# A change to a kernel

A Trainium2 kernel in Tile for eight cores. Each change is traced through the code before it is run; then its result is given, and at the end why.

## The inputs

From the reference program:

~~~python
D_MODEL = 2048
BATCH = 1
SEQ = 256
DEPTH = 1
HEAD_DIM = 64
MOBA_HEADS = 16
MOBA_BLOCK = 256
MOBA_TOPK = 3
MOBA_Q_CHUNK = 128
SWA_Q_HEADS = 16
SWA_KV_HEADS = 4
SWA_WINDOW = 128
SWA_BLOCK = 128
N_GROUPS = 4
EXPERTS_PER_GROUP = 8
N_EXPERTS = N_GROUPS * EXPERTS_PER_GROUP
EXPERT_TOP_K = 2
D_EXPERT = D_MODEL // 4
MOE_BLOCK = 128
RMS_EPS = 1e-6
MOBA_W = MOBA_HEADS * HEAD_DIM
SWA_Q_W = SWA_Q_HEADS * HEAD_DIM
SWA_KV_W = SWA_KV_HEADS * HEAD_DIM
IN_SIZES = [MOBA_W, MOBA_W, MOBA_W, SWA_Q_W, SWA_KV_W, SWA_KV_W, D_MODEL, D_MODEL]
IN_COLS = sum(IN_SIZES)
kernel_name = "hybrid_moba_swa_sink_hiermoe_block"
_drawn_inputs = setup_float32
def setup_float32(seed: int = 0) -> dict:
    key = jax.random.key(0)
    ks = jax.random.split(key, 20)
    L, D = DEPTH, D_MODEL
    f32 = jnp.float32
    nrm = lambda k, shape, fan_in: jax.random.normal(k, shape, f32) * fan_in ** -0.5
    gain = lambda k: 1.0 + 0.05 * jax.random.normal(k, (L, D), f32)
    return {
        "x": jax.random.normal(ks[0], (BATCH, SEQ, D), f32),
        "c": jax.random.normal(ks[1], (BATCH, D), f32),
        "w_ada": 0.5 * nrm(ks[2], (L, D, 6 * D), D),
        "b_ada": 0.02 * jax.random.normal(ks[3], (L, 6 * D), f32),
        "g_pre_mix": gain(ks[4]),
        "g_post_mix": gain(ks[5]),
        "w_in": nrm(ks[6], (L, D, IN_COLS), D),
        "swa_sinks": 0.5 * jax.random.normal(ks[7], (L, SWA_Q_HEADS), f32),
        "w_o_moba": nrm(ks[8], (L, MOBA_W, D), MOBA_W),
        "w_o_swa": nrm(ks[9], (L, SWA_Q_W, D), SWA_Q_W),
        "w_out": nrm(ks[10], (L, D, D), D),
        "g_pre_ffn": gain(ks[11]),
        "g_post_ffn": gain(ks[12]),
        "w_router_group": nrm(ks[13], (L, D, N_GROUPS), D),
        "b_router_group": 0.01 * jax.random.normal(ks[14], (L, N_GROUPS), f32),
        "w_router_expert": nrm(ks[15], (L, D, N_EXPERTS), D),
        "b_router_expert": 0.01 * jax.random.normal(ks[16], (L, N_EXPERTS), f32),
        "w_gate": nrm(ks[17], (L, N_EXPERTS, D, D_EXPERT), D),
        "w_up": nrm(ks[18], (L, N_EXPERTS, D, D_EXPERT), D),
        "w_down": nrm(ks[19], (L, N_EXPERTS, D_EXPERT, D), D_EXPERT),
    }
def setup_float32(seed=0):
    import zlib
    import numpy as np
    out = dict(_drawn_inputs(seed))
    spreads = {}
    factors = {'g_post_ffn': 4.168}
    for name, (base, spread) in spreads.items():
        noise = np.random.default_rng([zlib.crc32(name.encode()), seed]).standard_normal(out[name].shape)
        drawn = base * np.exp(spread * noise) if base else spread * noise
        out[name] = __import__('jax').numpy.asarray(drawn.astype(out[name].dtype))
    for name, factor in factors.items():
        out[name] = (out[name] * factor).astype(out[name].dtype)
    return out
def setup_inputs():
    return {k: jnp.asarray(v).astype(jnp.bfloat16) for k, v in setup_float32(0).items()}
~~~

## The kernel

This version passes the check below. Parts that the changes do not touch are left out, as marked.

~~~python
import ml_dtypes
import numpy as np
from concourse import mybir
import concourse.bass as bass
from concourse.libnrt import PhysicalAddress, get_dma_mask_from_physical, logical_to_physical_core_id
CORES = ("core_a", "core_b", "hbm")
G = [list(range(8))]
EPS = 1e-6
CAP = 64
NW = 14
DEPTH = 4
CHUNKS = ((0, 512), (512, 512), (1024, 512), (1536, 256), (1792, 256))
def input_shard_spec():
    return {
        "w_o_moba": (None, None, CORES),
        "w_o_swa": (None, None, CORES),
        "w_out": (None, CORES, None),
        "w_router_group": (None, CORES, None),
        "w_router_expert": (None, CORES, None),
        "w_gate": (None, CORES, None, None),
        "w_up": (None, CORES, None, None),
        "w_down": (None, CORES, None, None),
    }
def _tables():
    exp = np.zeros((8, 2, 128))
    for r in range(8):
        exp[r, r % 2, (r // 2) * 32:(r // 2) * 32 + 32] = 1
    c32 = exp.reshape(8, 256).astype(np.float32)
    heads = np.zeros((8, 8), np.float32)
    sl = 2.0 ** (-8.0 * np.arange(1, 17) / 16.0)
    for r in range(8):
        heads[r, :4] = sl[4 * (r % 4):4 * (r % 4) + 4]
        heads[r, 4:] = -1e30 if r < 4 else 0.0
    return c32, heads
def kernel(tc, ins, outs):
    nc = tc.nc
    f16, f32, bf = mybir.dt.float16, mybir.dt.float32, mybir.dt.bfloat16
    Act, Alu, AX = mybir.ActivationFunctionType, mybir.AluOpType, mybir.AxisListType
    V, S, PE, SP = nc.vector, nc.scalar, nc.tensor, nc.sync
    c32_np, heads_np = _tables()
    c32_d = nc.inline_tensor(c32_np, name="c32tab")
    heads_d = nc.inline_tensor(heads_np, name="headtab")
    with tc.sbuf_pool(name="w", bufs=NW) as wp, tc.sbuf_pool(name="a", bufs=1) as ap_, \
            tc.sbuf_pool(name="one", bufs=1) as one, tc.psum_pool(name="ps", bufs=1) as pp:
        oall = one.tile([128, 8, 512], f16, name="oall")
        d1 = one.tile([128, 2, 2048], f16, name="d1")
        H = one.tile([128, 2, 2048], f16, name="H")
        mod1 = one.tile([8, 2, 256], f32, name="mod1")
        mod2 = one.tile([8, 4, 256], f32, name="mod2")
        wrall = one.tile([128, 8, 72], bf, name="wrall")
        wmy = one.tile([128, 2, 4], f32, name="wmy")
        shared = [t[:] for t in (oall, d1, H, mod1, mod2, wrall, wmy)]
        with tc.collective(replica_groups=G, shared_outs=shared, sems=19) as cc, tc.manual_schedule():
            _body(tc, ins, outs, cc, wp, ap_, one, pp, oall, d1, H, mod1, mod2, wrall, wmy, c32_d, heads_d)
def _body(tc, ins, outs, cc, wp, ap_, one, pp, oall, d1, H, mod1, mod2, wrall, wmy, c32_d, heads_d):
    nc = tc.nc
    f16, f32, bf = mybir.dt.float16, mybir.dt.float32, mybir.dt.bfloat16
    Act, Alu, AX = mybir.ActivationFunctionType, mybir.AluOpType, mybir.AxisListType
    V, S, PE, SP, GP = nc.vector, nc.scalar, nc.tensor, nc.sync, nc.gpsimd
    early = tc.sbuf_pool(name="early", bufs=1)
    ep = early.__enter__()
    cur = [ep]
    def wt(shape, dt=bf):
        return wp.tile(shape, dt, tag="w", name="wtile")
    def at(shape, dt):
        return ap_.tile(shape, dt, tag="a", name="atile")
    BUFS = {"A": 4, "B": 2, "C": 1, "R": 1}
    def bank(tag, shape=(128, 512), dt=f32):
        return pp.tile(list(shape), dt, tag=tag, name="bank" + tag, bufs=BUFS[tag])
    sem_no = [0]
    def bcast(out_ap, in_ap, pattern, kw="repeat", sizes=None):
        sem = cc.sems[sem_no[0]]
        sem_no[0] += 1
        inc = cc.remote_dma_broadcast_einops(out_ap, in_ap, remote_sem=sem, sizes=sizes, **{kw: pattern})
        cc.wait_inc(sem, inc, acquire=[out_ap])
    chain = []
    def wdma(out, in_, bound=True):
        i = SP.dma_start(out=out, in_=in_)
        if bound:
            if len(chain) >= DEPTH:
                tc.add_manual_dep(i.ins, chain[-DEPTH].ins.name, mybir.DependencyInfo(mybir.DependencyClass.Sync, mybir.DependencyReason.DATA), reason="bound the weight DMAs in flight")
            chain.append(i)
    crow = one.tile([16, 128], bf, name="crow")
    x = wt([128, 2, 2048])
    xv = ins["x"][0].rearrange("(j p) f -> p j f", p=128)
    wdma(x[:, 0, :], xv[:, 0, :], False)
    SP.dma_start(out=crow[:], in_=ins["c"][0].rearrange("(t p) -> t p", p=128))
    wdma(x[:, 1, :], xv[:, 1, :], False)
    expand_t = one.tile([8, 256], f32, name="expand")
    expand = expand_t[:].rearrange("p (h m) -> p h m", h=2)
    psp = SP.partition_id()
    pve = V.partition_id()
    hi_sp, hi_ve = psp // 4, pve // 4
    wada = []
    def load_ada(c, bound=True):
        t = wt([128, 16, 256])
        for hf in range(4):
            wdma(t[:, 4 * hf:4 * hf + 4, :], ins["w_ada"][0, hf * 512:hf * 512 + 512, bass.ds(psp * 256 + c * 2048, 256)].rearrange("(t p) f -> p t f", p=128), bound)
        wada.append(t)
    bada = ep.tile([1, 2, 256], bf, name="bada")
    bada2 = ep.tile([8, 128], bf, name="bada2")
    grow = one.tile([8, 4, 256], bf, name="grow")
    wrs = one.tile([128, 2, 36], bf, name="wrs")
    rb = one.tile([32, 36], bf, name="rb")
    heads = one.tile([128, 8], f32, name="heads")
    sinkb = one.tile([128, 4], bf, name="sinkb")
    ksel = ep.tile([128, 4, 128], f16, name="ksel")
    xmy = one.tile([128, 512], bf, name="xmy")
    def load_grow(i, n):
        SP.dma_start(out=grow[:, i, :], in_=ins[n][0].rearrange("(r f) -> r f", r=8))
    load_ada(0, False)
    SP.dma_start(out=bada[:], in_=ins["b_ada"][:, 0:4096].rearrange("o (c f) -> o c f", c=2)[:, :, bass.ds(psp * 256, 256)])
    load_grow(0, "g_pre_mix")
    load_ada(1, False)
    smalls = [
        lambda: SP.dma_start(out=heads[:], in_=heads_d[bass.ds(psp, 1), :].broadcast_to([128, 8])),
        lambda: SP.dma_start(out=sinkb[:], in_=ins["swa_sinks"][0:1, bass.ds((psp & 3) * 4, 4)].broadcast_to([128, 4])),
        lambda: load_grow(1, "g_post_mix"),
        lambda: load_grow(2, "g_pre_ffn"),
        lambda: load_grow(3, "g_post_ffn"),
        lambda: SP.dma_start(out=wrs[:, :, 0:4], in_=ins["w_router_group"][0].rearrange("(t p) e -> p t e", p=128)),
        lambda: SP.dma_start(out=wrs[:, :, 4:36], in_=ins["w_router_expert"][0].rearrange("(t p) e -> p t e", p=128)),
        lambda: SP.dma_start(out=rb[:, 0:4], in_=ins["b_router_group"][0:1, :].broadcast_to([32, 4])),
        lambda: SP.dma_start(out=rb[:, 4:36], in_=ins["b_router_expert"][0:1, :].broadcast_to([32, 32])),
        lambda: SP.dma_start(out=expand_t[:], in_=c32_d[:, :]),
        lambda: SP.dma_start(out=bada2[:], in_=ins["b_ada"][0, 4096:12288].rearrange("(c f) -> c f", c=4)[:, bass.ds(psp * 256, 256)].rearrange("c (b f) -> c b f", b=2)),
    ]
    def load_in(off):
        t = wt([128, 16, 256])
        for hf in range(4):
            wdma(t[:, 4 * hf:4 * hf + 4, :], ins["w_in"][0, hf * 512:hf * 512 + 512, bass.ds(off, 256)].rearrange("(t p) f -> p t f", p=128))
            if smalls:
                smalls.pop(0)()
        return t
    low3 = ((1 - hi_sp) * 3) & psp
    wk = load_in(low3 * 256 + hi_sp * 3072 + 1024)
    wq = load_in((psp & 3) * 256 + hi_sp * 3072)
    wv = load_in(low3 * 256 + hi_sp * 2304 + 2048)
    mhalf = one.tile([128, 1], f32, name="mhalf")
    GP.memset(mhalf[:], -0.5)
    warm = one.tile([128, 1], f32, name="warm")
    S.activation(warm[:], mhalf[:], Act.Tanh)
    ones16 = one.tile([128, 128], f16, name="ones16")
    GP.memset(ones16[:], 1.0)
    ident = one.tile([128, 128], f16, name="ident")
    ident16 = ident[:]
    GP.affine_select(out=ident16, in_=ones16[:], pattern=[[-1, 128]], compare_op=Alu.is_equal, fill=0.0, base=0, channel_multiplier=1)
    dist = ep.tile([128, 384], f32, name="dist")
    far = ep.tile([128, 128], f32, name="far")
    upper_t = one.tile([128, 128], f16, name="upper")
    upper = upper_t[:]
    iota_t = one.tile([128, CAP], f16, name="iota")
    iota = iota_t[:]
    extra = one.tile([128, 2, 2048], f16, name="extra")
    def more_tables():
        GP.iota(dist[:, 0:128], [[1, 128]], base=0, channel_multiplier=-1, allow_small_or_imprecise_dtypes=True)
        GP.iota(dist[:, 128:384], [[1, 256]], base=-128, channel_multiplier=-1, allow_small_or_imprecise_dtypes=True)
        for c0 in (0, 256):
            GP.affine_select(out=dist[:, c0:c0 + 128], in_=dist[:, c0:c0 + 128], pattern=[[-1, 128]], compare_op=Alu.is_ge, fill=-1e30, base=0, channel_multiplier=1)
        GP.affine_select(out=far[:], in_=ones16[:], pattern=[[-1, 128]], compare_op=Alu.is_ge, fill=0.0, base=0, channel_multiplier=1)
        GP.affine_select(out=upper, in_=ones16[:], pattern=[[1, 128]], compare_op=Alu.is_gt, fill=0.0, base=0, channel_multiplier=-1)
        GP.iota(iota, [[1, CAP]], base=1, channel_multiplier=0, allow_small_or_imprecise_dtypes=True)
    def rstd_of(ss, rows, name, between=None):
        r = cur[0].tile([rows, 1], f32, name=name, bufs=2)
        V.tensor_scalar(out=r[:], in0=ss, scalar1=1.0 / 2048.0, scalar2=EPS, op0=Alu.mult, op1=Alu.add)
        r2 = cur[0].tile([rows, 1], f32, name=name + "p", bufs=2)
        GP.tensor_tensor(out=r2[:], in0=r[:], in1=mhalf[0:rows, :], op=Alu.pow)
        if between:
            between()
        return r2
    ctan = ep.tile([16, 128], f32, name="ctan")
    S.activation(ctan[:], crow[:], Act.Tanh, scale=0.5)
    csil = ep.tile([16, 128], f16, name="csil")
    V.scalar_tensor_tensor(out=csil[:], in0=ctan[:], scalar=1.0, in1=crow[:], op0=Alu.add, op1=Alu.mult)
    ctp = bank("B", (128, 16), f16)
    PE.transpose(ctp[:], csil[:], ident16[0:16, 0:16])
    condT = ep.tile([128, 16], f16, name="condT")
    V.tensor_scalar(out=condT[:], in0=ctp[:], scalar1=0.5, scalar2=None, op0=Alu.mult)
    xn = wt([128, 2, 2048], f16)
    xnT = wt([128, 16, 256], f16)
    hT = wt([128, 16, 256], f16)
    row1 = ep.tile([1, 2, 256], f32, name="row1")
    def mod_row(c):
        ps = bank("R", (1, 256))
        PE.matmul(ps[:], ones16[0:1, 0:1], bada[:, c, :], start=True, stop=False)
        for t in range(16):
            PE.matmul(ps[:], condT[:, t:t + 1], wada[c][:, t, :], start=False, stop=(t == 15))
        return ps
    for j in range(2):
        ss = ep.tile([128, 1], f32, name="ssx", bufs=2)
        S.activation(xn[:, j, :], x[:, j, :], Act.Square, accum_out=ss[:])
        r = rstd_of(ss[:], 128, "rsx")
        V.tensor_scalar(out=xn[:, j, :], in0=x[:, j, :], scalar1=r[:], scalar2=None, op0=Alu.mult)
    def xtrans(j):
        for g in range(2):
            tp = bank("B", (128, 8, 128), f16)
            for i in range(8):
                t = 8 * g + i
                PE.transpose(tp[:, i, :], xn[:, j, t * 128:(t + 1) * 128], ident16)
            (S.copy if g else V.tensor_copy)(xnT[:, 8 * g:8 * g + 8, j * 128:(j + 1) * 128], tp[:])
    ident32 = one.tile([128, 128], f32, name="ident32")
    GP.tensor_copy(ident32[:], ident16)
    more_tables()
    xtrans(0)
# ... lines 205 to 207 left out
    mine = ep.tile([128, 32], f16, name="mine")
    V.tensor_copy(mine[:], ident16[:, bass.ds((pve & 3) * 32, 32)])
    xhalf = at([128, 2048], bf)
    V.tensor_copy(xhalf[:], x[:, bass.ds(hi_ve, 1), :].rearrange("p o f -> p (o f)"))
    xps = bank("A")
    for q in range(4):
        PE.matmul(xps[q * 32:q * 32 + 32, :], mine[:], xhalf[:, q * 512:q * 512 + 512], start=True, stop=True, tile_position=(0, q * 32))
    S.copy(xmy[:], xps[:])
    rps = mod_row(1)
    V.tensor_copy(row1[:, 1, :], rps[:])
    bcast(mod1[:].rearrange("r c f -> r (c f)"), row1[:].rearrange("o c f -> o (c f)"), "R p f -> S (R p) f")
    sel = one.tile([128, 2, 32], f16, name="sel")
    GP.memset(sel[:], 0.0)
    bm = one.tile([128, 128], f32, name="bm")
    with nc.allow_low_precision("sums of one 1 and zeros"):
        for j in range(2):
            V.reduce_sum(out=sel[:, j, 16 * j:16 * j + 16], in_=ident16.rearrange("p (k a) -> p a k", a=16), axis=AX.X)
    V.reduce_sum(out=bm[:, 0:32], in_=ident16.rearrange("p (k a) -> p a k", a=32), axis=AX.X)
    for k in range(1, 4):
        GP.tensor_copy(bm[:, 32 * k:32 * k + 32], bm[:, 0:32])
    pick = ep.tile([128, 256], f16, name="pick")
    GP.memset(pick[:], 0.0)
    GP.tensor_copy(pick[:, 0:128], ident16)
    for c in range(2):
        g64 = (pve & 3) * 64 if c == 0 else 128 + (pve & 1) * 64 - (pve & 2) * 64
        for d in range(2):
            for hf in range(2):
                off = ((hi_ve * 255) & g64) + (1 - hi_ve) * (64 * hf if c == d else 128)
                V.tensor_copy(ksel[:, 2 * c + d, 64 * hf:64 * hf + 64], pick[:, bass.ds(off.with_bounds(max_val=192), 64)])
    arow = ep.tile([8, 256], f32, name="arow")
    V.scalar_tensor_tensor(out=arow[:], in0=mod1[:, 1, :], scalar=1.0, in1=grow[:, 0, :], op0=Alu.add, op1=Alu.mult)
    mtp = bank("B", (128, 4, 8))
    for b in range(2):
        PE.transpose(mtp[:, 2 + b, :], mod1[:, 0, b * 128:(b + 1) * 128], ident32[0:8, 0:8])
    for b in range(2):
        PE.transpose(mtp[:, b, :], arow[:, b * 128:(b + 1) * 128], ident32[0:8, 0:8])
    mcol = ep.tile([128, 4, 8], f32, name="mcol")
    V.tensor_copy(mcol[:], mtp[:])
    for t in range(16):
        R, b = t // 2, t % 2
        if t % 4 == 1:
            S.activation(hT[:, t, :], xnT[:, t, :], Act.Identity, scale=mcol[:, b, R:R + 1], bias=mcol[:, 2 + b, R:R + 1])
        else:
            (GP if t in (3, 7, 11) else V).tensor_scalar(out=hT[:, t, :], in0=xnT[:, t, :], scalar1=mcol[:, b, R:R + 1], scalar2=mcol[:, 2 + b, R:R + 1], op0=Alu.mult, op1=Alu.add)
    GP.memset(extra[:], 0.0)
    wga = load_in(psp * 256 + 4608)
    wgb = load_in(psp * 256 + 6656)
    wo = wt([128, 16, 256])
    for i, n in enumerate(("w_o_moba", "w_o_swa")):
        for hf in range(2):
            wdma(wo[:, 8 * i + 4 * hf:8 * i + 4 * hf + 4, :], ins[n][0, hf * 512:hf * 512 + 512, :].rearrange("(t p) f -> p t f", p=128))
    wout = wt([128, 2, 2048])
    for q in range(2):
        for hf in range(2):
            wdma(wout[:, hf, q * 1024:q * 1024 + 1024], ins["w_out"][0, hf * 128:hf * 128 + 128, q * 1024:q * 1024 + 1024])
    for c in range(2, 6):
        load_ada(c)
    wg, wu, wd = {}, {}, {}
    def load_half(name, e, h):
        t = wt([128, 8, 512])
        for hf in range(4):
            r0 = h * 1024 + hf * 256
            wdma(t[:, 2 * hf:2 * hf + 2, :], ins[name][0, e, r0:r0 + 256, :].rearrange("(t p) f -> p t f", p=128))
        return t
    for pr in range(2):
# ... lines 273 to 276 left out
        for h in range(2):
            for e in es:
                wd.setdefault(e, []).append(wt([128, 4, 1024]))
            for c0, n in CHUNKS if pr else [(c, 512) for c in range(0, 2048, 512)]:
                if c0 // 1024 != h:
                    continue
                lo = c0 % 1024
                for e in es:
                    for k in range(2):
                        wdma(wd[e][h][:, 2 * k:2 * k + 2, lo:lo + n], ins["w_down"][0, e, k * 256:k * 256 + 256, c0:c0 + n].rearrange("(t p) f -> p t f", p=128), pr == 0)
    QT = ep.tile([128, 2, 256], f16, name="QT")
    KT = ep.tile([128, 2, 256], f16, name="KT")
    VV = ep.tile([128, 2, 256], f16, name="VV")
    kf = ep.tile([128, 2, 256], f16, name="kf")
    kps = [bank("A", (128, 256)) for _ in range(2)]
    for t in range(16):
        for b in range(2):
            PE.matmul(kps[b][:], wk[:, t, b * 128:(b + 1) * 128], hT[:, t, :], start=(t == 0), stop=(t == 15))
    S.copy(kf[:, 0, :], kps[0][:])
    V.tensor_copy(kf[:, 1, :], kps[1][:])
    pen = ep.tile([128, 1], f32, name="pen")
    V.tensor_scalar(out=pen[:], in0=heads[:, 4:5], scalar1=-1.0, scalar2=-1e30, op0=Alu.mult, op1=Alu.add)
    V.scalar_tensor_tensor(out=dist[:, 128:256], in0=far[:], scalar=pen[:], in1=dist[:, 128:256], op0=Alu.mult, op1=Alu.add)
    sink8 = ep.tile([128, 4], f32, name="sink8")
    V.tensor_tensor(out=sink8[:], in0=sinkb[:], in1=heads[:, 4:8], op=Alu.add)
    for b in range(2):
        qps = bank("A", (128, 256))
        for t in range(16):
            PE.matmul(qps[:], wq[:, t, b * 128:(b + 1) * 128], hT[:, t, :], start=(t == 0), stop=(t == 15))
        V.tensor_scalar(out=QT[:, b, :], in0=qps[:], scalar1=0.125, scalar2=None, op0=Alu.mult)
        if b == 0:
            kp2 = bank("C", (128, 2, 256))
            for d in range(2):
                for c in range(2):
                    PE.matmul(kp2[:, d, :], ksel[:, 2 * c + d, :], kf[:, c, :], start=(c == 0), stop=(c == 1))
            S.copy(KT[:], kp2[:])
    oT = ep.tile([128, 2, 256], f16, name="oT")
    sc, P, PT = [], [], []
    V_ps = bank("C", (128, 2, 256))
    for h in range(4):
        b, o = h // 2, 64 * (h % 2)
        t = bank("A", (128, 384))
        PE.matmul(t[:, 0:128], QT[o:o + 64, b, 0:128], KT[o:o + 64, b, 0:128], start=True, stop=True)
        PE.matmul(t[:, 128:384], QT[o:o + 64, b, 128:256], KT[o:o + 64, b, 0:256], start=True, stop=True)
        sc.append(t)
    for j in range(2):
        for t in range(16):
            PE.matmul(V_ps[:, j, :], hT[:, t, j * 128:(j + 1) * 128], wv[:, t, :], start=(t == 0), stop=(t == 15))
    st = []
    def soft_a(h):
        s = ep.tile([128, 512], f32, name="s2", bufs=4)
        V.scalar_tensor_tensor(out=s[:, 0:384], in0=dist[:], scalar=heads[:, h:h + 1], in1=sc[h][:], op0=Alu.mult, op1=Alu.add)
        mx = ep.tile([128, 2], f32, name="mx", bufs=4)
        V.reduce_max(out=mx[:, 0:1], in_=s[:, 0:128], axis=AX.X)
        V.reduce_max(out=mx[:, 1:2], in_=s[:, 128:384], axis=AX.X)
        n = ep.tile([128, 2], f32, name="nm", bufs=4)
        V.tensor_scalar(out=n[:], in0=mx[:], scalar1=sink8[:, h:h + 1], scalar2=-1.0, op0=Alu.max, op1=Alu.mult)
        p = ep.tile([128, 384], f16, name="P", bufs=4)
        m = ep.tile([128, 2], f32, name="sm", bufs=4)
        S.activation(p[:, 0:128], s[:, 0:128], Act.Exp, bias=n[:, 0:1], accum_out=m[:, 0:1])
        S.activation(p[:, 128:384], s[:, 128:384], Act.Exp, bias=n[:, 1:2], accum_out=m[:, 1:2])
        es = ep.tile([128, 2], f32, name="es", bufs=4)
        S.activation(es[:], n[:], Act.Exp, bias=sink8[:, h:h + 1])
        P.append(p)
        st.append((m, es))
    def soft_b(h):
        m, es = st[h]
        p = P[h]
        r = ep.tile([128, 2], f32, name="rs", bufs=4)
        V.tensor_tensor(out=m[:], in0=m[:], in1=es[:], op=Alu.add)
        V.reciprocal(out=r[:], in_=m[:])
        V.tensor_scalar(out=p[:, 0:128], in0=p[:, 0:128], scalar1=r[:, 0:1], scalar2=None, op0=Alu.mult)
        V.tensor_scalar(out=p[:, 128:384], in0=p[:, 128:384], scalar1=r[:, 1:2], scalar2=None, op0=Alu.mult)
    def ptrans(h):
        tp = bank("B", (128, 384), f16)
        for i in range(3):
            PE.transpose(tp[:, i * 128:(i + 1) * 128], P[h][:, i * 128:(i + 1) * 128], ident16)
        t = ep.tile([128, 384], f16, name="PT", bufs=4)
        S.copy(t[:], tp[:])
        PT.append(t)
    def pv(b):
        ops = bank("A", (128, 256))
        for h in (2 * b, 2 * b + 1):
            o = 64 * (h % 2)
            PE.matmul(ops[o:o + 64, :], VV[:, 0, h * 64:h * 64 + 64], PT[h][:, 0:256], start=True, stop=False)
            PE.matmul(ops[o:o + 64, 128:256], VV[:, 1, h * 64:h * 64 + 64], PT[h][:, 256:384], start=False, stop=True)
        V.tensor_copy(oT[:, b, :], ops[:])
        bcast(oall[:, :, b * 256:b * 256 + 256], oT[:, b, :], "R p f -> S p R f")
    sg = ep.tile([128, 2, 512], f32, name="sg")
    def gate_mm(ps, w, b):
        for t in range(16):
            PE.matmul(ps[:, b, :], w[:, t, b * 128:(b + 1) * 128], hT[:, t, :], start=(t == 0), stop=(t == 15))
    soft_a(0)
    soft_a(1)
    soft_b(0)
    soft_a(2)
    soft_b(1)
    soft_a(3)
    for hv in range(4):
        off = (1 - hi_ve) * (64 * hv) + ((hi_ve * 3) & pve) * 64
        off = off.with_bounds(max_val=192)
        V.tensor_copy(VV[:, :, hv * 64:hv * 64 + 64], V_ps[:, :, bass.ds(off, 64)])
    gpa = bank("R", (128, 2, 256))
    gate_mm(gpa, wga, 0)
    ptrans(0)
    ptrans(1)
    soft_b(2)
    soft_b(3)
# ... lines 385 to 395 left out
    def mod_col(c):
        for b in range(2):
            k = 2 * (c - 2) + b
            for t in range(16):
                PE.matmul(mps[:, k:k + 1], wada[c][:, t, b * 128:(b + 1) * 128], condT[:, t:t + 1], start=(t == 0), stop=(t == 15))
    mod_col(2)
    yAB = [[bank("A", (128, 256)) for _ in range(2)] for _ in range(2)]
    for b in range(2):
        for c in range(2):
            for i in range(2):
                for R in range(4):
                    PE.matmul(yAB[i][c][:], wo[:, 8 * i + 2 * R + b, c * 128:(c + 1) * 128], oall[:, 4 * i + R, b * 256:b * 256 + 256], start=(b == 0 and R == 0), stop=(b == 1 and R == 3))
    yT = ep.tile([128, 2, 2, 128], f16, name="yT")
    for c in range(2):
        yA = ep.tile([128, 512], f32, name="s2", bufs=4)
        yB = ep.tile([128, 512], f32, name="s2", bufs=4)
        V.scalar_tensor_tensor(out=yA[:, 0:256], in0=sg[:, 0, c * 256:c * 256 + 256], scalar=1.0, in1=yAB[0][c][:], op0=Alu.add, op1=Alu.mult)
        V.scalar_tensor_tensor(out=yB[:, 0:256], in0=sg[:, 1, c * 256:c * 256 + 256], scalar=1.0, in1=yAB[1][c][:], op0=Alu.add, op1=Alu.mult)
        tok = lambda t: t[:, 0:256].rearrange("p (s j a) -> p s j a", j=2, a=16)
        V.tensor_tensor(out=yT[:, c].rearrange("p j (s a) -> p s j a", a=16), in0=tok(yA), in1=tok(yB), op=Alu.add)
    for c in range(3, 6):
        mod_col(c)
    mcs = ep.tile([128, 8], f32, name="mcs")
    S.copy(mcs[:], mps[:])
    rtp = bank("R", (8, 128))
    PE.transpose(rtp[:], mcs[:], ident32[:])
    row2 = ep.tile([8, 128], f32, name="row2")
    V.tensor_tensor(out=row2[:], in0=rtp[:], in1=bada2[:], op=Alu.add)
    bcast(mod2[:].rearrange("r c f -> r (c f)"), row2[:], "R p f -> S R (p f)")
    bcast(wrall[:], wrs[:].rearrange("p t e -> p (t e)"), "R p f -> S p R f")
    def sum_block(ps, d, c0, n):
        q, lo = c0 // 512, c0 % 512
        for j in range(2):
            PE.matmul(ps[q * 32:q * 32 + 32, lo:lo + n], sel[:, j, :], d[:, j, c0:c0 + n], start=(j == 0), stop=(j == 1), tile_position=(0, q * 32))
    yp = at([128, 2, 2048], f16)
    for q in range(4):
        qs = slice(q * 512, q * 512 + 512)
        for j in range(2):
            ps = bank("A")
            for c in range(2):
                PE.matmul(ps[:], yT[:, c, j, :], wout[:, c, qs], start=(c == 0), stop=(c == 1))
            if j:
                S.activation(yp[:, j, qs], ps[:], Act.Copy, scale=0.5)
            else:
                V.tensor_scalar(out=yp[:, j, qs], in0=ps[:], scalar1=0.5, scalar2=None, op0=Alu.mult)
        bcast(d1[:, :, qs], yp[:, :, qs], "R (S a) j f -> S (R a) j f", kw="rearrange")
# ... lines 442 to 445 left out
    wr32 = lp.tile([128, 16, 36], f32, name="wr32")
    GP.tensor_copy(wr32[:], wrall[:].rearrange("p r (t e) -> p (r t) e", t=2))
    gv = mod2
    V.tensor_tensor(out=gv[:, 0, :], in0=mod2[:, 0, :], in1=grow[:, 1, :], op=Alu.mult)
    V.scalar_tensor_tensor(out=gv[:, 2, :], in0=mod2[:, 2, :], scalar=1.0, in1=grow[:, 2, :], op0=Alu.add, op1=Alu.mult)
    V.tensor_tensor(out=gv[:, 3, :], in0=mod2[:, 3, :], in1=grow[:, 3, :], op=Alu.mult)
    GB = lp.tile([128, 4, 512], f32, name="GB")
    def gb_rows(i):
        ps = bank("R")
        for hh in range(2):
            PE.matmul(ps[:, hh * 256:hh * 256 + 256], expand[0:8, hh, :], gv[:, i, :], start=True, stop=True)
        S.copy(GB[:, i, :], ps[:])
    h2f = lp.tile([128, 512], f16, name="h2f")
    def row_rstd(src, name, between, split=False):
        ss = lp.tile([128, 2], f32, name=name + "s")
        parts = 2 if split else 1
        S.activation(h2f[:, 0:512 // parts], src[:, 0:512 // parts], Act.Square, accum_out=ss[:, 0:1])
        if split:
            V.scalar_tensor_tensor(out=h2f[:, 256:512], in0=src[:, 256:512], scalar=1.0, in1=src[:, 256:512], op0=Alu.mult, op1=Alu.mult, accum_out=ss[:, 1:2])
        ps = bank("B", (128, 1))
        for k in range(parts):
            PE.matmul(ps[:], bm[:], ss[:, k:k + 1], start=(k == 0), stop=(k == parts - 1))
        return rstd_of(ps[:], 128, name, between)
# ... lines 469 to 473 left out
    x2 = one.tile([128, 512], f32, name="x2")
    h2 = lp.tile([128, 512], f32, name="h2")
    r1 = row_rstd(y1, "r1", lambda: V.tensor_tensor(out=h2[:], in0=y1[:], in1=GB[:, 0, :], op=Alu.mult))
    V.scalar_tensor_tensor(out=x2[:], in0=h2[:], scalar=r1[:], in1=xmy[:], op0=Alu.mult, op1=Alu.add)
    gb_rows(1)
    r2 = row_rstd(x2, "r2", lambda: V.tensor_tensor(out=h2[:], in0=x2[:], in1=GB[:, 2, :], op=Alu.mult), True)
    V.scalar_tensor_tensor(out=h2[:], in0=h2[:], scalar=r2[:], in1=GB[:, 1, :], op0=Alu.mult, op1=Alu.add)
# ... lines 481 to 489 left out
    h2T = lp.tile([128, 4, 128], f32, name="h2T")
# ... lines 491 to 495 left out
    L = lp.tile([32, 36], f32, name="L")
    V.tensor_tensor(out=L[:], in0=lps[:], in1=rb[:], op=Alu.add)
    gmx = lp.tile([32, 2], f32, name="gmx")
    V.reduce_max(out=gmx[:, 0:1], in_=L[:, 0:4], axis=AX.X)
    V.tensor_scalar(out=gmx[:, 1:2], in0=gmx[:, 0:1], scalar1=-1.0, scalar2=None, op0=Alu.mult)
    eg = lp.tile([32, 4], f32, name="eg")
    gs = lp.tile([32, 1], f32, name="gs")
    S.activation(eg[:], L[:, 0:4], Act.Exp, bias=gmx[:, 1:2], accum_out=gs[:])
    pen = lp.tile([32, 4], f32, name="pen")
    V.tensor_scalar(out=pen[:], in0=L[:, 0:4], scalar1=gmx[:, 0:1], scalar2=1e30, op0=Alu.is_ge, op1=Alu.mult)
    V.tensor_scalar(out=pen[:], in0=pen[:], scalar1=-1e30, scalar2=None, op0=Alu.add)
    eL = lp.tile([32, 4, 8], f32, name="eL")
    V.tensor_tensor(out=eL[:], in0=L[:, 4:36].rearrange("p (g e) -> p g e", g=4), in1=pen[:].unsqueeze(2).broadcast_to([32, 4, 8]), op=Alu.add)
    eLf = eL[:].rearrange("p g e -> p (g e)")
    t8 = lp.tile([32, 8], f32, name="t8")
    V.max(out=t8[:], in_=eLf)
    nt1 = lp.tile([32, 1], f32, name="nt1")
    V.tensor_scalar(out=nt1[:], in0=t8[:, 0:1], scalar1=-1.0, scalar2=None, op0=Alu.mult)
    ex = lp.tile([32, 32], f32, name="ex")
    S.activation(ex[:], eLf, Act.Exp, bias=nt1[:])
    wt_ = lp.tile([32, 32], f32, name="wt_")
    den = lp.tile([32, 1], f32, name="den")
    V.scalar_tensor_tensor(out=wt_[:], in0=eLf, scalar=t8[:, 1:2], in1=ex[:], op0=Alu.is_ge, op1=Alu.mult, accum_out=den[:])
    V.tensor_tensor(out=den[:], in0=den[:], in1=gs[:], op=Alu.mult)
    fac = lp.tile([32, 1], f32, name="fac")
    V.reciprocal(out=fac[:], in_=den[:])
    V.tensor_scalar(out=wt_[:], in0=wt_[:], scalar1=fac[:], scalar2=None, op0=Alu.mult)
    bcast(wmy[:], wt_[:], "R (j p) (S e) -> S (R p) j e", kw="rearrange", sizes={"j": 2, "e": 4})
    gb_rows(3)
    M = lp.tile([128, 2, 4], f16, name="M")
    V.tensor_scalar(out=M[:], in0=wmy[:], scalar1=0.0, scalar2=None, op0=Alu.is_gt)
# ... lines 527 to 532 left out
    pm = lp.tile([128, 8], f32, name="pm")
    V.scalar_tensor_tensor(out=pm[:], in0=pos[:, 0:2, :].rearrange("p j e -> p (j e)"), scalar=1.0, in1=M[:].rearrange("p j e -> p (j e)"), op0=Alu.add, op1=Alu.mult)
    OH = lp.tile([128, 2, 4 * CAP], f16, name="OH")
    OHv = OH[:].rearrange("p j (e s) -> p (j e) s", s=CAP)
    V.tensor_tensor(out=OHv, in0=iota.unsqueeze(1).broadcast_to([128, 8, CAP]), in1=pm[:].unsqueeze(2).broadcast_to([128, 8, CAP]), op=Alu.is_equal)
    most = lp.tile([1, 4], f32, name="most")
    V.reduce_max(out=most[:, 0:1], in_=pos[0:1, 2, :], axis=AX.X)
    V.tensor_scalar(out=most[:, 1:2], in0=most[:, 0:1], scalar1=float(CAP), scalar2=None, op0=Alu.is_gt)
    V.tensor_scalar(out=most[:, 2:3], in0=most[:, 0:1], scalar1=float(2 * CAP), scalar2=most[:, 1:2], op0=Alu.is_gt, op1=Alu.add)
    V.tensor_scalar(out=most[:, 3:4], in0=most[:, 0:1], scalar1=float(3 * CAP), scalar2=most[:, 2:3], op0=Alu.is_gt, op1=Alu.add)
    rounds = lp.tile([1, 1], mybir.dt.int32, name="rounds")
    V.tensor_copy(rounds[:], most[:, 3:4])
    XG = at([128, 16, 4 * CAP], f16)
    for g in range(8):
        ps = bank("A", (128, 2, 4 * CAP))
# ... lines 548 to 555 left out
    OHW = lp.tile([128, 2, 4 * CAP], f16, name="OHW")
    V.scalar_tensor_tensor(out=OHW[:].rearrange("p j (e s) -> p (j e) s", s=CAP), in0=OHv, scalar=0.5, in1=wmy[:].rearrange("p j e -> p (j e)").unsqueeze(2).broadcast_to([128, 8, CAP]), op0=Alu.mult, op1=Alu.mult)
# ... lines 558 to 561 left out
    SC = lp.tile([128, 4, 128], f16, name="SC")
    V.tensor_copy(SC[:], tp[:])
    ET = mybir.EngineType
# ... lines 565 to 567 left out
    xo = lp.tile([128, 4, CAP], f16, name="xo")
    xg = lp.tile([128, 16, CAP], f16, name="xg")
    xz = lp.tile([CAP, 512], f16, name="xz")
    xs = lp.tile([CAP, 2, 128], f16, name="xs")
    xp = lp.tile([128, 2], f32, name="xp")
    xsil = lp.tile([128, 4, CAP], f32, name="xsil")
    xact = lp.tile([128, 4, CAP], f16, name="xact")
    wbuf = oall[:].bitcast(bf)
    def overflow(rnd, e):
        V.tensor_scalar(out=xp[:], in0=pmv[:, :, e], scalar1=float(-CAP * rnd), scalar2=None, op0=Alu.add)
# ... lines 578 to 606 left out
        V.scalar_tensor_tensor(out=xsil[:], in0=xsil[:], scalar=1.0, in1=gx[0][:], op0=Alu.add, op1=Alu.mult)
        V.tensor_tensor(out=xact[:], in0=xsil[:], in1=gx[1][:], op=Alu.mult)
# ... lines 609 to 618 left out
    xsum = [lp.tile([128, 4, CAP], f32, name="xsum%d" % i) for i in range(2)]
    pmv = pm[:].rearrange("p (j e) -> p j e", e=4)
    def gu_tiles():
        return (bank("B", (128, 8, CAP)), lp.tile([128, 4, CAP], f32, name="sil", bufs=2), lp.tile([128, 4, CAP], f16, name="act", bufs=2))
    def gate_up(e, gu, sil, act):
        for w, m0 in ((wg[e], 0), (wu[e], 4)):
            for t in range(16):
                for c in range(4):
                    PE.matmul(gu[:, m0 + c, :], w[t // 8][:, t % 8, c * 128:(c + 1) * 128], XG[:, t, e * CAP:(e + 1) * CAP], start=(t == 0 and c == 0), stop=(t == 15 and c == 3))
        S.activation(sil[:], gu[:, 0:4, :], Act.Tanh, scale=0.5)
        V.scalar_tensor_tensor(out=sil[:], in0=sil[:], scalar=1.0, in1=gu[:, 0:4, :], op0=Alu.add, op1=Alu.mult)
        V.tensor_tensor(out=act[:], in0=sil[:], in1=gu[:, 4:8, :], op=Alu.mult)
        return act
    first = (bank("C", (128, 8, CAP)),) + gu_tiles()[1:]
# ... lines 633 to 640 left out
    Z = oall[:].rearrange("p r f -> p (r f)").rearrange("p (j f) -> p j f", j=2)
    yp2 = H
    for pr in range(2):
# ... lines 644 to 649 left out
        def down(ci):
            c0, n = CHUNKS[ci] if pr else (512 * ci, 512)
            z = bank("B")
            for k0 in range(0, 4, 2):
                for i in range(2):
                    for k in (k0, k0 + 1):
                        PE.matmul(z[64 * i:64 * i + 64, 0:n], acts[i][:, k, :], wd[2 * pr + i][c0 // 1024][:, k, c0 % 1024:c0 % 1024 + n], start=(k == 0), stop=(k == 3))
            (V.tensor_copy if ci % 2 else S.copy)(Z[:, pr, c0:c0 + n], z[:, 0:n])
        def combine0(ci):
            cs = slice(512 * ci, 512 * ci + 512)
            for j in range(2):
                ps = bank("A")
                PE.matmul(ps[:], SC[:, j, :], Z[:, 0, cs], start=True, stop=True)
                V.tensor_tensor(out=extra[:, j, cs], in0=ps[:], in1=extra[:, j, cs], op=Alu.add)
        def combine(ci):
            c0, n = CHUNKS[ci]
            for j in (1, 0):
                ps = bank("A")
                on_act = j == 1 and ci % 2 == 1 or j == 1 and ci == 4
                if on_act:
                    PE.matmul(ps[:, 0:n], ident16, extra[:, j, c0:c0 + n], start=True, stop=False)
                PE.matmul(ps[:, 0:n], SC[:, 2 + j, :], Z[:, 1, c0:c0 + n], start=not on_act, stop=True)
                if on_act:
                    S.copy(yp2[:, j, c0:c0 + n], ps[:, 0:n])
                else:
                    V.tensor_tensor(out=yp2[:, j, c0:c0 + n], in0=ps[:, 0:n], in1=extra[:, j, c0:c0 + n], op=Alu.add)
            if ci:
                b0 = 0 if ci == 1 else c0
                bcast(d1[:, :, b0:c0 + n], yp2[:, :, b0:c0 + n], "R (S a) j f -> S (R a) j f", kw="rearrange")
        nch = len(CHUNKS) if pr else 4
        for ci in range(nch):
            down(ci)
            if ci > 0:
                (combine if pr else combine0)(ci - 1)
        (combine if pr else combine0)(nch - 1)
    fo = h2
    ss3 = lp.tile([128, 1], f32, name="ss3")
    def last_sum(ps, rows):
        S.activation(h2f[rows, :], ps[rows, :], Act.Square, accum_out=ss3[rows, :])
        V.tensor_tensor(out=fo[rows, :], in0=ps[rows, :], in1=GB[rows, 3, :], op=Alu.mult)
    y2 = bank("C")
    for c0, n in CHUNKS[:2]:
        sum_block(y2, d1, c0, n)
    last_sum(y2, slice(0, 64))
    y2 = bank("R")
    for c0, n in CHUNKS[2:]:
        sum_block(y2, d1, c0, n)
    last_sum(y2, slice(64, 128))
    ps = bank("B", (128, 1))
    PE.matmul(ps[:], bm[:], ss3[:], start=True, stop=True)
    r3 = rstd_of(ps[:], 128, "r3")
    fb = lp.tile([128, 512], bf, name="fb")
    V.scalar_tensor_tensor(out=fb[:], in0=fo[:], scalar=r3[:], in1=x2[:], op0=Alu.mult, op1=Alu.add)
    fin = [cc.sems[sem_no[0] + q] for q in range(4)]
    for arm in tc.SwitchCoreId([mybir.EngineType.Pool], n=512):
        rank = arm.logical % 8
        base = arm.logical - rank
        phys = [logical_to_physical_core_id(base + k, arm.node_id_4, trn_type="TRN2") for k in range(8)]
        to = PhysicalAddress.from_phys(phys[0])
        masks = [get_dma_mask_from_physical(p, phys[0]) for p in phys]
        for q in range(4):
            rows = slice(32 * q, 32 * q + 32)
            cc.remote_dma(oall[rows, rank, :].bitcast(bf), fb[rows, :], remote_sem=fin[q], pid=to.pnc, routing_id=to.rid, dma_engine_mask=masks[rank])
        if rank == 0:
            for q in range(4):
                cc.wait_inc(fin[q], sum(m.bit_count() for m in masks), acquire=[oall[32 * q:32 * q + 32, :, :]])
    ov = outs[0][0].rearrange("(r t) f -> t r f", t=32)
    for q in range(4):
        (SP, S)[q % 2].dma_start(out=ov[:, :, q * 512:q * 512 + 512], in_=oall[q * 32:q * 32 + 32, :, :].bitcast(bf))
    late.__exit__(None, None, None)
~~~

## The check

Each version is built for the chip and then run in the instruction-level simulator with its race detector on. The run must end, and the outputs must be finite and agree with the reference within bounds. A version can fail by a data race, a semaphore race, a deadlock, NaN or inf, wrong values, a read of memory that it has not written, or a refusal by the build. The simulator fills memory that was never written with NaN and refuses most reads of bytes that still belong to an earlier tile. Tile gives a tile its slot at its first write; tiles of one tag take their slots in the order in which the code first writes them, while other ready work may be reordered; a deadlock over slots is found when the kernel is built.

## Change 1, to the kernel above

~~~diff
--- before.py
+++ after.py
@@ -26,11 +26,7 @@
     for r in range(8):
         exp[r, r % 2, (r // 2) * 32:(r // 2) * 32 + 32] = 1
     c32 = exp.reshape(8, 256).astype(np.float32)
-    heads = np.zeros((8, 8), np.float32)
-    sl = 2.0 ** (-8.0 * np.arange(1, 17) / 16.0)
-    for r in range(8):
-        heads[r, :4] = sl[4 * (r % 4):4 * (r % 4) + 4]
-        heads[r, 4:] = -1e30 if r < 4 else 0.0
+    heads = (2.0 ** (-8.0 * np.arange(1, 17) / 16.0)).reshape(8, 2).astype(np.float32)
     return c32, heads
 def kernel(tc, ins, outs):
     nc = tc.nc
@@ -90,7 +86,7 @@
     expand = expand_t[:].rearrange("p (h m) -> p h m", h=2)
     psp = SP.partition_id()
     pve = V.partition_id()
-    hi_sp, hi_ve = psp // 4, pve // 4
+    hi_ve = pve // 4
     wada = []
     def load_ada(c, bound=True):
         t = wt([128, 16, 256])
@@ -102,9 +98,8 @@
     grow = one.tile([8, 4, 256], bf, name="grow")
     wrs = one.tile([128, 2, 36], bf, name="wrs")
     rb = one.tile([32, 36], bf, name="rb")
-    heads = one.tile([128, 8], f32, name="heads")
-    sinkb = one.tile([128, 4], bf, name="sinkb")
-    ksel = ep.tile([128, 4, 128], f16, name="ksel")
+    heads = one.tile([128, 2], f32, name="heads")
+    sinkb = one.tile([128, 2], bf, name="sinkb")
     xmy = one.tile([128, 512], bf, name="xmy")
     def load_grow(i, n):
         SP.dma_start(out=grow[:, i, :], in_=ins[n][0].rearrange("(r f) -> r f", r=8))
@@ -113,8 +108,8 @@
     load_grow(0, "g_pre_mix")
     load_ada(1, False)
     smalls = [
-        lambda: SP.dma_start(out=heads[:], in_=heads_d[bass.ds(psp, 1), :].broadcast_to([128, 8])),
-        lambda: SP.dma_start(out=sinkb[:], in_=ins["swa_sinks"][0:1, bass.ds((psp & 3) * 4, 4)].broadcast_to([128, 4])),
+        lambda: SP.dma_start(out=heads[:], in_=heads_d[bass.ds(psp, 1), :].broadcast_to([128, 2])),
+        lambda: SP.dma_start(out=sinkb[:], in_=ins["swa_sinks"][0:1, bass.ds(psp * 2, 2)].broadcast_to([128, 2])),
         lambda: load_grow(1, "g_post_mix"),
         lambda: load_grow(2, "g_pre_ffn"),
         lambda: load_grow(3, "g_post_ffn"),
@@ -132,10 +127,19 @@
             if smalls:
                 smalls.pop(0)()
         return t
-    low3 = ((1 - hi_sp) * 3) & psp
-    wk = load_in(low3 * 256 + hi_sp * 3072 + 1024)
-    wq = load_in((psp & 3) * 256 + hi_sp * 3072)
-    wv = load_in(low3 * 256 + hi_sp * 2304 + 2048)
+    def load_cols(t, lo, off, n, parts):
+        m = 16 // parts
+        for hf in range(parts):
+            wdma(t[:, m * hf:m * hf + m, lo:lo + n], ins["w_in"][0, hf * m * 128:(hf + 1) * m * 128, bass.ds(off, n)].rearrange("(t p) f -> p t f", p=128))
+            if smalls:
+                smalls.pop(0)()
+    wk, wq, wv = wt([128, 16, 192]), wt([128, 16, 256]), wt([128, 16, 192])
+    load_cols(wk, 0, psp * 128 + 1024, 128, 2)
+    load_cols(wk, 128, psp // 2 * 64 + 4096, 64, 1)
+    load_cols(wq, 0, psp * 128, 128, 2)
+    load_cols(wq, 128, psp * 128 + 3072, 128, 2)
+    load_cols(wv, 0, psp * 128 + 2048, 128, 2)
+    load_cols(wv, 128, psp // 2 * 64 + 4352, 64, 1)
     mhalf = one.tile([128, 1], f32, name="mhalf")
     GP.memset(mhalf[:], -0.5)
     warm = one.tile([128, 1], f32, name="warm")
@@ -146,7 +150,7 @@
     ident16 = ident[:]
     GP.affine_select(out=ident16, in_=ones16[:], pattern=[[-1, 128]], compare_op=Alu.is_equal, fill=0.0, base=0, channel_multiplier=1)
     dist = ep.tile([128, 384], f32, name="dist")
-    far = ep.tile([128, 128], f32, name="far")
+    dist2 = ep.tile([128, 384], f32, name="dist2")
     upper_t = one.tile([128, 128], f16, name="upper")
     upper = upper_t[:]
     iota_t = one.tile([128, CAP], f16, name="iota")
@@ -157,7 +161,6 @@
         GP.iota(dist[:, 128:384], [[1, 256]], base=-128, channel_multiplier=-1, allow_small_or_imprecise_dtypes=True)
         for c0 in (0, 256):
             GP.affine_select(out=dist[:, c0:c0 + 128], in_=dist[:, c0:c0 + 128], pattern=[[-1, 128]], compare_op=Alu.is_ge, fill=-1e30, base=0, channel_multiplier=1)
-        GP.affine_select(out=far[:], in_=ones16[:], pattern=[[-1, 128]], compare_op=Alu.is_ge, fill=0.0, base=0, channel_multiplier=1)
         GP.affine_select(out=upper, in_=ones16[:], pattern=[[1, 128]], compare_op=Alu.is_gt, fill=0.0, base=0, channel_multiplier=-1)
         GP.iota(iota, [[1, CAP]], base=1, channel_multiplier=0, allow_small_or_imprecise_dtypes=True)
     def rstd_of(ss, rows, name, between=None):
@@ -225,15 +228,6 @@
     V.reduce_sum(out=bm[:, 0:32], in_=ident16.rearrange("p (k a) -> p a k", a=32), axis=AX.X)
     for k in range(1, 4):
         GP.tensor_copy(bm[:, 32 * k:32 * k + 32], bm[:, 0:32])
-    pick = ep.tile([128, 256], f16, name="pick")
-    GP.memset(pick[:], 0.0)
-    GP.tensor_copy(pick[:, 0:128], ident16)
-    for c in range(2):
-        g64 = (pve & 3) * 64 if c == 0 else 128 + (pve & 1) * 64 - (pve & 2) * 64
-        for d in range(2):
-            for hf in range(2):
-                off = ((hi_ve * 255) & g64) + (1 - hi_ve) * (64 * hf if c == d else 128)
-                V.tensor_copy(ksel[:, 2 * c + d, 64 * hf:64 * hf + 64], pick[:, bass.ds(off.with_bounds(max_val=192), 64)])
     arow = ep.tile([8, 256], f32, name="arow")
     V.scalar_tensor_tensor(out=arow[:], in0=mod1[:, 1, :], scalar=1.0, in1=grow[:, 0, :], op0=Alu.add, op1=Alu.mult)
     mtp = bank("B", (128, 4, 8))
@@ -249,6 +243,8 @@
             S.activation(hT[:, t, :], xnT[:, t, :], Act.Identity, scale=mcol[:, b, R:R + 1], bias=mcol[:, 2 + b, R:R + 1])
         else:
             (GP if t in (3, 7, 11) else V).tensor_scalar(out=hT[:, t, :], in0=xnT[:, t, :], scalar1=mcol[:, b, R:R + 1], scalar2=mcol[:, 2 + b, R:R + 1], op0=Alu.mult, op1=Alu.add)
+    GP.tensor_copy(dist2[:], dist[:])
+    GP.affine_select(out=dist2[:, 128:256], in_=dist2[:, 128:256], pattern=[[1, 128]], compare_op=Alu.is_gt, fill=-1e30, base=0, channel_multiplier=-1)
     GP.memset(extra[:], 0.0)
     wga = load_in(psp * 256 + 4608)
     wgb = load_in(psp * 256 + 6656)
@@ -286,33 +282,25 @@
                         wdma(wd[e][h][:, 2 * k:2 * k + 2, lo:lo + n], ins["w_down"][0, e, k * 256:k * 256 + 256, c0:c0 + n].rearrange("(t p) f -> p t f", p=128), pr == 0)
     QT = ep.tile([128, 2, 256], f16, name="QT")
     KT = ep.tile([128, 2, 256], f16, name="KT")
-    VV = ep.tile([128, 2, 256], f16, name="VV")
-    kf = ep.tile([128, 2, 256], f16, name="kf")
+    VV = ep.tile([128, 2, 192], f16, name="VV")
     kps = [bank("A", (128, 256)) for _ in range(2)]
     for t in range(16):
-        for b in range(2):
-            PE.matmul(kps[b][:], wk[:, t, b * 128:(b + 1) * 128], hT[:, t, :], start=(t == 0), stop=(t == 15))
-    S.copy(kf[:, 0, :], kps[0][:])
-    V.tensor_copy(kf[:, 1, :], kps[1][:])
-    pen = ep.tile([128, 1], f32, name="pen")
-    V.tensor_scalar(out=pen[:], in0=heads[:, 4:5], scalar1=-1.0, scalar2=-1e30, op0=Alu.mult, op1=Alu.add)
-    V.scalar_tensor_tensor(out=dist[:, 128:256], in0=far[:], scalar=pen[:], in1=dist[:, 128:256], op0=Alu.mult, op1=Alu.add)
+        PE.matmul(kps[0][:], wk[:, t, 0:128], hT[:, t, :], start=(t == 0), stop=(t == 15))
+    S.copy(KT[:, 0, :], kps[0][:])
+    for t in range(16):
+        PE.matmul(kps[1][:], wk[:, t, 128:192].unsqueeze(1).broadcast_to([128, 2, 64]), hT[:, t, :], start=(t == 0), stop=(t == 15))
+    S.copy(KT[:, 1, :], kps[1][:])
     sink8 = ep.tile([128, 4], f32, name="sink8")
-    V.tensor_tensor(out=sink8[:], in0=sinkb[:], in1=heads[:, 4:8], op=Alu.add)
+    GP.memset(sink8[:], -1e30)
+    GP.tensor_copy(sink8[:, 2:4], sinkb[:])
     for b in range(2):
         qps = bank("A", (128, 256))
         for t in range(16):
             PE.matmul(qps[:], wq[:, t, b * 128:(b + 1) * 128], hT[:, t, :], start=(t == 0), stop=(t == 15))
         V.tensor_scalar(out=QT[:, b, :], in0=qps[:], scalar1=0.125, scalar2=None, op0=Alu.mult)
-        if b == 0:
-            kp2 = bank("C", (128, 2, 256))
-            for d in range(2):
-                for c in range(2):
-                    PE.matmul(kp2[:, d, :], ksel[:, 2 * c + d, :], kf[:, c, :], start=(c == 0), stop=(c == 1))
-            S.copy(KT[:], kp2[:])
     oT = ep.tile([128, 2, 256], f16, name="oT")
     sc, P, PT = [], [], []
-    V_ps = bank("C", (128, 2, 256))
+    V_ps = bank("C", (128, 2, 192))
     for h in range(4):
         b, o = h // 2, 64 * (h % 2)
         t = bank("A", (128, 384))
@@ -325,7 +313,7 @@
     st = []
     def soft_a(h):
         s = ep.tile([128, 512], f32, name="s2", bufs=4)
-        V.scalar_tensor_tensor(out=s[:, 0:384], in0=dist[:], scalar=heads[:, h:h + 1], in1=sc[h][:], op0=Alu.mult, op1=Alu.add)
+        V.scalar_tensor_tensor(out=s[:, 0:384], in0=(dist, dist2)[h // 2][:], scalar=heads[:, h % 2:h % 2 + 1], in1=sc[h][:], op0=Alu.mult, op1=Alu.add)
         mx = ep.tile([128, 2], f32, name="mx", bufs=4)
         V.reduce_max(out=mx[:, 0:1], in_=s[:, 0:128], axis=AX.X)
         V.reduce_max(out=mx[:, 1:2], in_=s[:, 128:384], axis=AX.X)
@@ -358,8 +346,9 @@
         ops = bank("A", (128, 256))
         for h in (2 * b, 2 * b + 1):
             o = 64 * (h % 2)
-            PE.matmul(ops[o:o + 64, :], VV[:, 0, h * 64:h * 64 + 64], PT[h][:, 0:256], start=True, stop=False)
-            PE.matmul(ops[o:o + 64, 128:256], VV[:, 1, h * 64:h * 64 + 64], PT[h][:, 256:384], start=False, stop=True)
+            v0 = min(h, 2) * 64
+            PE.matmul(ops[o:o + 64, :], VV[:, 0, v0:v0 + 64], PT[h][:, 0:256], start=True, stop=False)
+            PE.matmul(ops[o:o + 64, 128:256], VV[:, 1, v0:v0 + 64], PT[h][:, 256:384], start=False, stop=True)
         V.tensor_copy(oT[:, b, :], ops[:])
         bcast(oall[:, :, b * 256:b * 256 + 256], oT[:, b, :], "R p f -> S p R f")
     sg = ep.tile([128, 2, 512], f32, name="sg")
@@ -372,10 +361,7 @@
     soft_a(2)
     soft_b(1)
     soft_a(3)
-    for hv in range(4):
-        off = (1 - hi_ve) * (64 * hv) + ((hi_ve * 3) & pve) * 64
-        off = off.with_bounds(max_val=192)
-        V.tensor_copy(VV[:, :, hv * 64:hv * 64 + 64], V_ps[:, :, bass.ds(off, 64)])
+    V.tensor_copy(VV[:], V_ps[:])
     gpa = bank("R", (128, 2, 256))
     gate_mm(gpa, wga, 0)
     ptrans(0)
@@ -400,11 +386,10 @@
                 PE.matmul(mps[:, k:k + 1], wada[c][:, t, b * 128:(b + 1) * 128], condT[:, t:t + 1], start=(t == 0), stop=(t == 15))
     mod_col(2)
     yAB = [[bank("A", (128, 256)) for _ in range(2)] for _ in range(2)]
-    for b in range(2):
+    for i in range(2):
         for c in range(2):
-            for i in range(2):
-                for R in range(4):
-                    PE.matmul(yAB[i][c][:], wo[:, 8 * i + 2 * R + b, c * 128:(c + 1) * 128], oall[:, 4 * i + R, b * 256:b * 256 + 256], start=(b == 0 and R == 0), stop=(b == 1 and R == 3))
+            for R in range(8):
+                PE.matmul(yAB[i][c][:], wo[:, 8 * i + R, c * 128:(c + 1) * 128], oall[:, R, i * 256:i * 256 + 256], start=(R == 0), stop=(R == 7))
     yT = ep.tile([128, 2, 2, 128], f16, name="yT")
     for c in range(2):
         yA = ep.tile([128, 512], f32, name="s2", bufs=4)
@@ -686,18 +671,20 @@
     ss3 = lp.tile([128, 1], f32, name="ss3")
     def last_sum(ps, rows):
         S.activation(h2f[rows, :], ps[rows, :], Act.Square, accum_out=ss3[rows, :])
+    def last_scale(ps, rows):
         V.tensor_tensor(out=fo[rows, :], in0=ps[rows, :], in1=GB[rows, 3, :], op=Alu.mult)
     y2 = bank("C")
     for c0, n in CHUNKS[:2]:
         sum_block(y2, d1, c0, n)
     last_sum(y2, slice(0, 64))
+    last_scale(y2, slice(0, 64))
     y2 = bank("R")
     for c0, n in CHUNKS[2:]:
         sum_block(y2, d1, c0, n)
     last_sum(y2, slice(64, 128))
     ps = bank("B", (128, 1))
     PE.matmul(ps[:], bm[:], ss3[:], start=True, stop=True)
-    r3 = rstd_of(ps[:], 128, "r3")
+    r3 = rstd_of(ps[:], 128, "r3", lambda: last_scale(y2, slice(64, 128)))
     fb = lp.tile([128, 512], bf, name="fb")
     V.scalar_tensor_tensor(out=fb[:], in0=fo[:], scalar=r3[:], in1=x2[:], op0=Alu.mult, op1=Alu.add)
     fin = [cc.sems[sem_no[0] + q] for q in range(4)]
~~~

### Trace

1. Hunks, in the diff's order.
 - `_tables`: `heads` becomes an (8, 2) table of slopes.
 - `hi_sp` is removed and `hi_ve` kept.
 - `heads` and `sinkb` become [128, 2]; `ksel` is removed; their two DMAs in `smalls` change shape, and that of `sinkb` its index too.
 - `load_cols` fills `wk` [128,16,192], `wq` [128,16,256] and `wv` [128,16,192], tag "w".
 - `far` is dropped, `dist2` added; the `pick`/`ksel` build is removed; two GP instructions write `dist2` after hT.
 - K projection: two PSUM groups go straight to `KT`, the second with a repeated stationary operand; `kf`, `pen` and `kp2` are removed; `sink8` is written by GP.
 - `V_ps`, `VV` shrink to 192 columns; `soft_a`, `pv` and the VV copy are re-indexed.
 - The `yAB` loop is reordered and reads `oall` by `i`.
 - `last_scale` is split out of `last_sum`; its second call moves inside `rstd_of`.

2. Weight columns. `IN_SIZES` puts MOBA q at 0, k at 1024, v at 2048, SWA q at 3072, k at 4096, v at 4352, gates at 4608. Core 0 loads q 0..127, k 1024..1151, v 2048..2175, SWA q 3072..3199, SWA k 4096..4159, SWA v 4352..4415. Core 5 takes SWA q heads 10 and 11 and kv head 2 (`5 // 2 * 64` = 128); four q heads share a kv head, and 10 // 4 = 2. Core 7 ends at 4352+192+64 = 4608, in bounds. With parts=2, m=8, rows 0..1023 fill t 0..7 and 1024..2047 fill 8..15; parts=1 fills all 16. Columns 0..127 and 128..191 (or 255) cover each tile, so nothing read is unwritten.

3. Do the smalls still all get issued? There are 11. The pops are 2+1+2+2+2+1 = 10, where three `load_in` calls gave 12. In order: heads, sinkb; grow1; grow2, grow3; wrs twice; rb twice; expand. `bada2` remains, and `load_in(psp * 256 + 4608)` pops it after its first DMA. Its reader, `in1=bada2[:]` for `row2`, comes much later in the code, so the dependency is recorded against a written tile.

4. Slots of tag "w": 14. First writes run x, ada0, ada1, wk, wq, wv, xn, xnT, hT, wga, wgb, wo, wout, ada2: fourteen. The order is the same as before although `wk, wq, wv` are created on one line. A [.,16,192] bf16 tile takes 6144 bytes in a slot of 8192. Each bounded DMA waits on the fourth one before it, always earlier in the SP stream. No cycle arises.

5. SBUF growth in `early`: dist2 adds 1536 bytes; ksel 1024, far 512, pick 512, kf 1024 and 256 of VV go. Use falls.

6. Masks. `dist` is f-p with -1e30 above the diagonal in the two diagonal blocks. Formerly SWA cores got `far` (1 where p-f>=0) times -1e30 on columns 128..255. Now `dist2` copies `dist` and keeps f-p>0 there, filling -1e30 elsewhere: the same set. Query 128+p against key f is at distance 128+p-f, below 128 exactly when f>p. The smallest slope, 2^-8, leaves about -3.9e27, so the exponential is 0 and stays finite. Does the second GP instruction read stale bytes? It reads the partitions each core itself wrote, and the Trainium skill's GPSIMD page warns only about partitions written by a different Q7 core; Tile tracks the dependency besides. `dist` comes from `more_tables()`, called earlier, and nothing now alters it afterwards.

7. Slopes and sinks. Row r of the table holds slopes 2r and 2r+1. Heads h=0,1 (MOBA) and h=2,3 (SWA) both have global numbers 2r+h%2, and the old table also gave the two families the same 16 slopes. `sink8` is -1e30 in columns 0,1 and sinks 2r,2r+1 in 2,3. For h=0, `n` = -max(score, -1e30) is finite, and exp(n-1e30)=0, so a denominator is the plain sum, with at least the diagonal term. GP memset then GP copy are on SBUF only, and sinkb's DMA was issued as the second small.

8. Is the repeated weight operand legal? `wk[:, t, 128:192].unsqueeze(1).broadcast_to([128, 2, 64])` has dim 0 as partitions, then steps 0 and 1 with counts 2 and 64: M=128, matching `kps[1]`'s 128 partitions, and K=128. The SBUF page of the Trainium skill asks that partitions come from dim 0 alone and that later dims be element steps; this fits. It is a read, so repetition does not overlap a write. The skill does not give a rule about a zero step in LDWEIGHTS, so a small build risk remains. In value, output rows 0..63 and 64..127 are the same K head, which `KT[o:o+64, 1, :]` needs for h=2 and h=3.

9. PSUM. `kps[0]`, `kps[1]` and the two `qps` take A buffers in code order; `sc` then reuses buffers after copies already issued on S and V. `KT` no longer needs bank C. `V_ps` is 2*192*4 = 1536 bytes, one bank. Its j=0 group ends at t=15 before j=1 starts, so the second `first_mm` clears bits of a finished group only. `VV` receives the whole tile in one copy before `pv`, with v0 = 0, 64, 128, 128 for h = 0..3.

10. Output projection. The broadcast puts core R's `oT[:, b, :]` into `oall[:, R, b*256:...]`; b=0 now means MOBA columns R*128..R*128+127 and b=1 the SWA ones. `wo[:, 8*i+R]` holds rows R*128+p of the matching matrix. i=1, R=7 reads wo 15 and oall[:, 7, 256:512]: consistent. Groups start at R=0 and stop at R=7, each in its own A bank, first written [0][0], [0][1], [1][0], [1][1], equal to creation order. `yT` uses [0][c] with gate 0 and [1][c] with gate 1, as before. The broadcasts and semaphores are unchanged in number.

11. Tail. The first half still scales before `y2` is rebound. The second `last_scale(y2, slice(64, 128))` runs inside `rstd_of` after the GP power is issued, with `y2` the R bank, before `fb` reads `fo`. The PE sum needs only `ss3`, written for rows 0..63 and 64..127 by S. No later tile takes bank R, and Tile orders S and V on that bank.

12. Partly left out: lines 385 to 395 and others, whose use of the removed names cannot be seen; printed uses of `hi_ve`, `mine` and `xhalf` remain valid.

13. No fault follows. The riskiest access is the zero-step stationary read, closed by its shape M=128 and the dim-0 rule; after it comes the late `bada2` load, closed by the pop in `wga`. The forecast is a pass.

Verdict before the run: it passes the check (chance of passing: 88 in 100).

### Result

The version was refused by the build.

~~~text
AssertionError: matmul: the stationary operand (lhsT) lowers to [[3072, 128], [0, 2], [1, 64]], which must be a [K, M] pattern with exactly one free dimension (got 3 dims including the partition dim); slice or rearrange lhsT so its free dims merge (the compiler back end: "RHS AP can only have one free dimension")
~~~

## Trying a fix

The build refuses a matmul whose stationary operand has two free dimensions. In [[3072, 128], [0, 2], [1, 64]], 3072 is the row of `wk`, 16 * 192 elements, over 128 partitions; [0, 2] and [1, 64] come from `wk[:, t, 128:192].unsqueeze(1).broadcast_to([128, 2, 64])`. A step of 0 cannot merge with a step of 1 into one run of 128 columns. The change's new `kps[1]` matmul brought this in. Step 8 checked M=128 and the partition dimension, but not the number of free dimensions. The repair here gives each matmul one contiguous [128, 64] slice and still fills both halves of `kps[1]`. Two groups of M=64, as `pv` writes its halves, do so without widening `wk`, another load or a copy. No other printed matmul has a repeated stationary operand.

~~~diff
--- before.py
+++ after.py
@@ -288,6 +288,7 @@
         PE.matmul(kps[0][:], wk[:, t, 0:128], hT[:, t, :], start=(t == 0), stop=(t == 15))
     S.copy(KT[:, 0, :], kps[0][:])
-    for t in range(16):
-        PE.matmul(kps[1][:], wk[:, t, 128:192].unsqueeze(1).broadcast_to([128, 2, 64]), hT[:, t, :], start=(t == 0), stop=(t == 15))
+    for o in (0, 64):
+        for t in range(16):
+            PE.matmul(kps[1][o:o + 64, :], wk[:, t, 128:192], hT[:, t, :], start=(t == 0), stop=(t == 15))
     S.copy(KT[:, 1, :], kps[1][:])
     sink8 = ep.tile([128, 4], f32, name="sink8")
~~~

Each stationary operand becomes [[3072, 128], [1, 64]], one free dimension. The groups write partitions 0..63 and 64..127, so the second start clears no bits of the first, and `KT` receives the same head twice. Sixteen matmuls are added, but no tile, DMA or semaphore. `pv` already uses such outputs with K=128 and M=64. What remains is a fault later in the build, which this refusal may have hidden, or one in left-out lines. Chance of passing: 88 in 100.

The patched version passed the check.

The pass confirms that a [128, 64] slice per matmul has a legal form and that two groups on separate halves of `kps[1]` give correct K for both SWA query heads; the patched version was not run on a chip. The patch cures the fault for the check. It gives up filling both halves with one matmul per `t`: 32 matmuls replace 16, with `wk` still 192 columns wide. No other printed matmul needs mending.

## Why change 1 failed

The rule that decides comes from the message: a stationary operand must be a [K, M] pattern with exactly one free dimension. A repeated unit-step block such as [1, 64] merges into a single run only if the outer step equals the length of the inner run, and a repeat, with its step of 0, never has that step. Before the change the K projection read the plain slice `wk[:, t, b * 128:(b + 1) * 128]`, one unit-step run, and the duplication of heads was left to the `ksel` matmuls, whose stationary operands were plain slices too.

On a chip. The build refuses this version, so no program exists and nothing reaches a chip.

The trace in hindsight. Step 8 went wrong. It wrote out the pattern correctly, "steps 0 and 1 with counts 2 and 64", and closed it with M=128 and the rule that partitions come from dim 0. That rule governs partitions, not how many free dimensions a stationary operand may have. The step left the zero step as "a small build risk", and step 13 called it closed "by its shape M=128 and the dim-0 rule".

The printed code gave a warning: the other stationary operands shown, such as `wq[:, t, b * 128:(b + 1) * 128]`, `VV[:, 0, v0:v0 + 64]` and `sel[:, j, :]`, each have a single free run. The repeated view was a new form. The message states the exact limit. The same code also held a legal way to fill both halves: `pv` writes `ops[o:o + 64, :]` from 64-column slices, and the patched version follows it.

Step 3 is right that the new loads pop 10 of the smalls and that `load_in(psp * 256 + 4608)` pops `bada2`. Its count for the old code is off by one: the three `load_in` calls tested `if smalls:` 12 times, but the list holds 11 entries, so they popped 11.

To carry over. When a change puts a broadcast or rearranged view into a matmul's lhsT, lower it to step and count pairs and check that the free dimensions merge into one; a correct M does not show that. A step of 0 before a unit-step run such as [1, 64] does not merge.
